# A change to a kernel

A Trainium2 kernel in raw Bass. Each change is traced through the code before it is run; then its result is given, and at the end why.

## The inputs

From the reference program:

~~~python
D_MODEL = 1024
BATCH = 1
SEQ = 512
DEPTH = 1
PLE_DIM = 256
MLA_HEADS = 4
QK_NOPE_DIM = 128
QK_ROPE_DIM = 64
QK_HEAD_DIM = QK_NOPE_DIM + QK_ROPE_DIM
V_HEAD_DIM = 128
Q_LORA_RANK = 256
KV_LORA_RANK = 128
ROPE_THETA = 10000.0
MLA_WIDTH = MLA_HEADS * V_HEAD_DIM
Q_BLOCK = 128
MLSTM_HEADS = 4
MLSTM_HEAD_DIM = 128
MLSTM_WIDTH = MLSTM_HEADS * MLSTM_HEAD_DIM
CONV_WIDTH = 4
CHUNK = 64
D_MIX = MLA_WIDTH + MLSTM_WIDTH
IN_SIZES = (Q_LORA_RANK, KV_LORA_RANK, QK_ROPE_DIM, MLSTM_WIDTH, MLSTM_WIDTH, MLSTM_WIDTH, MLSTM_WIDTH, MLSTM_HEADS, MLSTM_HEADS)
D_IN = sum(IN_SIZES)
D_FF = ((8 * D_MODEL + 3 * 256 - 1) // (3 * 256)) * 256
EPS = 1e-6
DIFF_HEADS = 4
DIFF_HEAD_DIM = 64
DIFF_WIDTH = DIFF_HEADS * 2 * DIFF_HEAD_DIM
FOX_HEADS = 8
FOX_HEAD_DIM = 64
FOX_WIDTH = FOX_HEADS * FOX_HEAD_DIM
MIX_WIDTH = DIFF_WIDTH + FOX_WIDTH
IN_COLS = 3 * DIFF_WIDTH + 3 * FOX_WIDTH + FOX_HEADS
D_FF_2 = 4 * D_MODEL
N_BUCKETS = 32
MAX_DISTANCE = 128
NEG = -1e30
def setup_inputs(seed=0):
    out = dict(first_inputs(seed))
    for name, value in second_inputs(seed + 1).items():
        if name != "x":
            out[name + "_2"] = value
    return out
def setup_inputs(seed=0):
    import zlib
    import numpy as np
    out = dict(_drawn_inputs(seed))
    spreads = {}
    factors = {'q_norm': 4.841,
     'kv_norm': 2.756,
     'conv_b': 14.835,
     'gate_bias_i': 200.0,
     'b_f_2': 48.032,
     'lam_q1_2': 200.0,
     'lam_k1_2': 4.229,
     'lam_q2_2': 120.336,
     'lam_k2_2': 21.592,
     'subln_g_2': 2.743,
     'mlstm_norm': 5.226}
    for name, (base, spread) in spreads.items():
        noise = np.random.default_rng([zlib.crc32(name.encode()), seed]).standard_normal(out[name].shape)
        drawn = base * np.exp(spread * noise) if base else spread * noise
        out[name] = __import__('jax').numpy.asarray(drawn.astype(out[name].dtype))
    for name, factor in factors.items():
        out[name] = (out[name] * factor).astype(out[name].dtype)
    return out
~~~

## The kernel

This version passes the check below. Parts that the changes do not touch are left out, as marked.

~~~python
import math
from contextlib import ExitStack
import numpy as np
import concourse.bass as bass
from concourse import mybir
F32 = mybir.dt.float32
F32R = mybir.dt.float32r
I32 = mybir.dt.int32
ALU = mybir.AluOpType
ACT = mybir.ActivationFunctionType
AXIS_X = mybir.AxisListType.X
P = 128
S = 512
ST = S // P
# ... lines 15 to 19 left out
ML_H, ML_D, ML_W, TAPS = 4, 128, 512, 4
# ... lines 21 to 45 left out
CONV = [f"m{c}{h}" for h in range(ML_H) for c in "qk"]
DENSE = [f"m{c}{h}" for h in range(ML_H) for c in "qko"[:2 + (h < 2)]] + ["mo2", "mo3"]
PHASES = [("mv", 4), ("rg", 1), ("cq0", 1), ("cq1", 1), ("ckv", 1)] + [(key, 1) for key in DENSE] + [
          ("exp0", 1), ("exp1", 1), ("exp2", 1), ("out1", KD), ("glu_rest", 2 * KF1 - 4), ("down1", 3 * KD), ("proj", 2), ("ple", KD),
          ("dq0", 1), ("dk0", 1), ("dv", 4), ("dq1", 1), ("dk1", 1), ("dq2", 1), ("dk2", 1), ("dq3", 1), ("dk3", 1),
          ("fq0", 1), ("fk0", 1), ("gates2", 1), ("fq1", 1), ("fk1", 1), ("fv", 4),
          ("fq2", 1), ("fk2", 1), ("fq3", 1), ("fk3", 1), ("out2a", KD // 2), ("out2b", KD // 2),
          ("up_0_rest", HALF2 - 4), ("down_0", 2 * KD), ("up_1", HALF2), ("down_1", 2 * KD)]
GROUP = 4
SLAB0, NSLABS = {}, 0
for _name, _n in PHASES:
    SLAB0[_name] = NSLABS
# ... lines 58 to 75 left out
NORMS = ([("attn_pre", KD, KD - 1), ("cq", 2, 0), ("ckv", 1, 0), ("ml", ML_H, 0)]
         + [("attn_post", KD, KD), ("attn_post_b", 2, 1), ("ffn_pre", KD, KD - 1), ("ffn_post", KD, KD + 1), ("pre_2", KD, KD - 1)]
         + [("df", DF_H, 0)]
         + [("post_2", KD, KD), ("post_2_b", 4, 3), ("mlp_pre_2", KD, KD - 1), ("mlp_post_2", KD, KD), ("mlp_post_2_b", 1, 0)])
NORM_NO, SQ0, ADD0, RSTD0 = {}, {}, {}, {}
_sq = _add = NRSTD = 0
for _n, (_name, _t, _a) in enumerate(NORMS):
    NORM_NO[_name], SQ0[_name], ADD0[_name] = _n, _sq, _add
    if _name.endswith("_b"):
        RSTD0[_name] = RSTD0[_name[:-2]]
    else:
        RSTD0[_name] = NRSTD
        NRSTD += _t if _name in ("ml", "df") else 1
# ... lines 89 to 101 left out
SPLITS = ([f"mv{t}" for t in range(ST)] + ["kpe0", "kpe1"] + CONV[0:2] + ["cq0", "cq1", "ckv"] + CONV[2:]
          + ["qpe0"] + [f"v{t}" for t in range(ST)] + ["kn0", "qn0", "kn1", "qn1", "qpe1", "kn2", "kn3", "qn2", "qn3"] + ["p0", "p1"]
          + ["dq0", "dk0"] + [f"bias{h}" for h in range(4)] + [f"dv{t}" for t in range(ST)]
          + ["dq1", "dk1", "dq2", "dk2", "dq3", "dk3", "fq0", "fk0", "fq1", "fk1"]
          + ["ncum"] + [f"fv{t}" for t in range(ST)] + ["fq2", "fk2", "fq3", "fk3"])
SPLIT_NO = {name: n for n, name in enumerate(SPLITS)}
ATTN = ["ml", "mla", "df", "fx"]
PASSES = {"first": ("ml", "mla"), "df": ("df",), "fx": ("fx",)}
HEADS = {"ml": ML_H, "mla": MLA_H, "df": DF_H, "fx": FX_H}
PER_UNIT = {"ml": (1, 1), "mla": (1, 1), "df": (2, 2), "fx": (1, 1)}
def units_of(g):
    return sum(HEADS[a] * ST for a in PASSES[g])
def unit_at(g, v):
    for a in PASSES[g]:
# ... lines 116 to 124 left out
EXPANSIONS = {0: "qpe0", 1: "qpe1", 3: "v0", 5: "v1", 7: "v2", 8: "v3", 10: "kn0", 11: "qn0", 13: "kn1", 14: "qn1",
              16: "qpe2", 17: "qpe3", 19: "kn2", 20: "kn3", 21: "qn2", 23: "qn3"}
EXPANDED = list(EXPANSIONS.values())
EXPANSION_SLAB = {key: ("exp0", "exp1", "exp2")[(key in ("kn0", "kn1", "kn2", "kn3", "qn0", "qn1")) + 2 * (key in ("qpe2", "qpe3", "qn2", "qn3"))]
                  for key in EXPANDED}
EXPANSION_BLOCK = {"qpe0": 0, "qpe1": 2, "v0": 4, "v1": 4, "v2": 4, "v3": 4, "kn0": 0, "kn1": 1, "kn2": 2, "kn3": 3, "qn0": 4, "qn1": 6,
                   "qpe2": 0, "qpe3": 2, "qn2": 4, "qn3": 6}
LAST_EXPANSION = ("v3", "kn3", "qn3")
ML_STAT, ML_SPREAD = 24, 26
GATE_TANH = {4: 2, 10: 3}
FILLS = {"first": ({step: (key, 0, KD) for step, key in EXPANSIONS.items()}
                   | {ML_STAT: ("mlstat", 0, KD)} | {ML_SPREAD + h: (f"mlnorm{h}", 0, KD) for h in range(ML_H)}
                   | {32: ("out1_0", 4, 6), 33: ("out1_0", 6, 8), 34: ("out1_1", 4, 6), 35: ("out1_1", 6, 8)}),
         "df": (halves("dk1", 0, 1) | halves("dq2", 2, 3) | halves("dk2", 4, 5) | halves("dq3", 6, 7) | halves("dk3", 8, 9)
# ... lines 139 to 145 stand in the diff
def fill_begun(a, step):
    f = FILLS[a].get(step)
    return f[0] if f and f[1] == 0 else None
def fill_ended(a, step):
    f = FILLS[a].get(step)
    return f[0] if f and f[2] == (KD // 2 if f[0][:2] == "oa" else KD) else None
PROJECTED = ["dq0", "dk0", "dq1", "dk1", "dq2", "dk2", "dq3", "dk3", "fq0", "fk0", "fq1", "fk1", "fq2", "fk2", "fq3", "fk3"]
SCORE0, EXP0, UNIT0, HEAD0 = {}, {}, {}, {}
_s = _e = _u = _h = 0
for _name in ATTN:
    SCORE0[_name], EXP0[_name], UNIT0[_name], HEAD0[_name] = _s, _e, _u, _h
    _s += HEADS[_name] * ST * PER_UNIT[_name][0]
    _e += HEADS[_name] * ST * PER_UNIT[_name][1]
    _u += HEADS[_name] * ST
    _h += HEADS[_name] if _name != "ml" else 0
# ... lines 161 to 167 stand in the diff
CONVERT_AHEAD = {1: 7, 2: 8, 3: 9, 5: 10, 7: 11, 9: 12}
CONVERT_BEFORE = {1: 7, 2: 8, 4: 9, 6: 10, 8: 11, 10: 12}
PAIR_START, PAIR_COLS = (0, 3 * P), 11 * P
MIX_HI, MIX_LO, SET = 0, 8, 16
QH, QL, KH, KL, VH, VL, BIAS = (SET + n for n in (0, 4, 8, 12, 16, 20, 12))
A_QPE, A_KPE_H, A_KPE_L = (SET + 25, SET + 29, SET + 8, SET + 12), SET + 27, SET + 28
# ... lines 174 to 180 stand in the diff
HALF = P // 2
def df_tiles(h):
    first = SET + 6 * (h % 2)
# ... lines 184 to 192 left out
    return (df_tiles(h) if key[0] == "d" else FX_TILES[h])[key[1]]
def low_tiles(key):
# ... lines 195 to 201 stand in the diff
def at(n, it, per):
    return it * per + n
def at_head(a, step, lag):
    first = 0
    for other in PASSES[a] if a in PASSES else PASSES["first"]:
# ... lines 207 to 209 left out
    h = (step - lag) // ST - first
    return h if step >= lag and (step - lag) % ST == 0 and 0 <= h < HEADS[a] else None
def first_turn(it):
    return isinstance(it, int) and it == 0
def plan_psum(sem):
    uses, freed = {}, {}
    def use(key, bank, full, free, turns=1, step=0):
        uses[key] = (bank, freed.get(bank), full)
        freed[bank] = (free[0], free[1] + (turns - 1) * step)
    def slab(name, n=0):
        return (sem.slab_used, SLAB0[name] + n + 1)
    def split(name):
        return (sem.operand_lo, SPLIT_NO[name] + 1)
# ... lines 223 to 226 left out
    def fill(key):
        own = SECOND_FILL_BANK if key in SECOND_FILLS else STAT_BANK
# ... lines 229 to 234 left out
        elif key in EXPANDED:
            n = EXPANDED.index(key)
            filled = slab(EXPANSION_SLAB[key]) if key in LAST_EXPANSION else (sem.expanded, sum(k not in LAST_EXPANSION for k in EXPANDED[:n + 1]))
            use(key, own, filled, (sem.rope_read, 2 + int(key[3])) if key[:3] == "qpe" else split(key))
# ... lines 239 to 242 left out
            filled = (sem.spread_ready, NORM_NO["ml"] + 1) if h == ML_H - 1 else (sem.ml_spread, h + 1)
# ... lines 244 to 246 left out
    def attention(g):
        for step in range(units_of(g) + LAG_TAIL[g]):
            if fill_begun(g, step) and fill_begun(g, step) not in SECOND_FILLS:
                fill(fill_begun(g, step))
        for v in range(units_of(g)):
            a, u = unit_at(g, v)
            per, _ = PER_UNIT[a]
            for j in range(per):
                n = SCORE0[a] + per * u + j
                free = (sem.gated, u + 1) if a == "ml" else (sem.exp_done, EXP0[a] + PER_UNIT[a][1] * u + j + 1)
                use(("score", a, u, j), SCORE_BANKS[a][(per * u + j) % len(SCORE_BANKS[a])], (sem.score_ready, n + 1), free)
            n = UNIT0[a] + u
            use(("pT", a, u), PT_BANKS[a][n % len(PT_BANKS[a])], (sem.pT_ready, n + 1), (sem.pT_lo, n + 1))
            if u % ST == ST - 1:
                n = HEAD0[a] + u // ST
                free = {"ml": (sem.ml_kept, u // ST + 1), "df": (sem.ctx_read, u // ST + 1),
                        "fx": (sem.ctx_summed, u // ST + 1) if u // ST < FX_H - 1 else (sem.mix_lo, FX_SPLIT[FX_H - 1] + 1)}
                use(("ctx", a, u // ST), CTX_BANKS[a][u // ST % len(CTX_BANKS[a])], (sem.ctx_ready, (UNIT0[a] + u + 1) // 2), free.get(a, (sem.mix_lo, n + 1)))
    def second_fills(g):
        for step in range(units_of(g) + LAG_TAIL[g]):
            if fill_begun(g, step) in SECOND_FILLS:
                fill(fill_begun(g, step))
    for t in range(ST):
        use(f"mv{t}", t, slab("mv", 3), split(f"mv{t}"))
# ... lines 271 to 275 left out
    for n, name in enumerate(DENSE):
# ... lines 277 to 279 left out
        taken = (sem.gate_in, int(name[2]) + 1) if name[1] == "o" else (sem.conv_in, CONV.index(name) + 1)
# ... lines 281 to 296 left out
        use(("first", "glu", i), i, (sem.group_done, 1), glu_free(i))
# ... lines 298 to 312 left out
    for t in range(ST):
        use(f"dv{t}", t, slab("dv", 3), split(f"dv{t}"))
    attention("df")
    n = NORM_NO["df"]
    use(("stat", "df"), STAT_BANK, (sem.stat_ready, n + 1), (sem.root_done, n + 1))
    for t in range(ST):
        use(f"fv{t}", (2, 6, 3, 4)[t], slab("fv", 3), split(f"fv{t}"))
    for h in range(DF_H):
        filled = (sem.spread_ready, n + 1) if h == DF_H - 1 else (sem.df_spread, h + 1)
        use(("spread", f"df{h}"), DF_SPREAD_BANKS[h], filled, (sem.head_normed, ML_H + h + 1))
    attention("fx")
    second_fills("fx")
# ... lines 325 to 337 left out
                use(("first", "up", i), (0, 1, 4, 5)[i], (sem.group_done, 2), (sem.relu_done, i + 1))
# ... lines 339 to 355 left out
        self.slab_lo = new("slab_lo")
# ... lines 357 to 367 left out
        self.sq_done = new("sq_done")
# ... lines 369 to 393 left out
        self.operand_lo = new("operand_lo")
        self.out_gate = new("out_gate")
# ... lines 396 to 398 left out
        self.exp_done = new("exp_done")
        self.gated = new("gated")
        self.probs_ready = new("probs_ready")
        self.pT_ready = new("pT_ready")
        self.pT_hi = new("pT_hi")
        self.pT_lo = new("pT_lo")
        self.ctx_ready = new("ctx_ready")
# ... lines 406 to 410 left out
        self.ml_kept = new("ml_kept")
# ... lines 412 to 468 left out
def build(nc, xT, pT_in, pos_in, cols_in, square_in, onehot_in, relb_in, stream, out):
    scratch = nc.dram_tensor("bias_rows", [DF_H, S], F32, kind="Internal").ap()
    decay_rows = nc.dram_tensor("decay_rows", [ML_H, S], F32, kind="Internal").ap()
    with ExitStack() as ctx:
        def sb(name, shape, dt):
            return ctx.enter_context(nc.sbuf_tensor(name, shape, dt))
# ... lines 475 to 480 left out
        early = nc.alloc_sbuf_tensor_at("early", [P, SET, S], F32, offset=arena_at + -arena_at % 32)
# ... lines 482 to 502 left out
        bank = [ctx.enter_context(nc.psum_tensor(f"bank{n}", [P, S], F32)) for n in range(8)]
# ... lines 504 to 511 left out
        sem = Semaphores(lambda name: ctx.enter_context(nc.semaphore(name)))
        uses = plan_psum(sem)
        aside_loaded = [ctx.enter_context(nc.semaphore(f"aside_loaded{n}")) for n in range(GROUP)]
        slab_loaded = [ctx.enter_context(nc.semaphore(f"slab_loaded{n}")) for n in range(2)]
        key_twice = [ctx.enter_context(nc.semaphore(f"key_twice{h}")) for h in range(DF_H)]
        fox_query_set = [ctx.enter_context(nc.semaphore(f"fox_query_set{p}")) for p in range(FX_H // 2)]
        fox_key_set = [ctx.enter_context(nc.semaphore(f"fox_key_set{p}")) for p in range(FX_H // 2)]
        fox_rows_set = [ctx.enter_context(nc.semaphore(f"fox_rows_set{h}")) for h in range(FX_H)]
        decay_loaded = [ctx.enter_context(nc.semaphore(f"decay_loaded{h}")) for h in range(ML_H)]
        x_loaded = [ctx.enter_context(nc.semaphore(f"x_loaded{k}")) for k in range(KD)]
        def full(eng, key, it=0, step=0):
            b, _, (filled, value) = uses[key]
            eng.wait_ge(filled, at(value, it, step))
            return bank[b]
# ... lines 526 to 535 left out
            if i == 1:
                return probsT[:, part, P:3 * P].rearrange("p (j q) -> p j q", q=P)
            return probsT[:, part, start:start + n * 2 * P].rearrange("p (j q) -> p j q", q=2 * P)[:, 0:i + 1, i % 2 * P:(i % 2 + 1) * P]
# ... lines 539 to 552 stand in the diff
        def aside(s, low):
            first = FIRST_AT + s % GROUP * 4 + 2 * low
            return arena[:, first:first + 2].rearrange("p t n -> p (t n)")
# ... lines 556 to 558 left out
        def decays(h):
            n = DECAYS[h]
            return early[:, n] if n < SET else arena[:, n].bitcast(F32)
# ... lines 562 to 581 left out
        block = ctx.enter_context(nc.Block())
        @block.sync
        def _(sp):
# ... lines 585 to 600 left out
            def twice(h):
                sp.wait_ge(sem.operand_lo, SPLIT_NO[f"dk{h}"] + 1)
# ... lines 603 to 606 left out
            def fox_query(p):
                sp.wait_ge(sem.operand_hi, SPLIT_NO[f"fq{p}"] + 1)
# ... lines 609 to 611 left out
            def fox_key(p):
                sp.wait_ge(sem.operand_hi, SPLIT_NO[f"fk{p}"] + 1)
# ... lines 614 to 616 left out
            def fox_rows():
                sp.wait_ge(sem.operand_lo, SPLIT_NO["ncum"] + 1)
# ... lines 619 to 630 left out
            load_aside("glu", SCORE0["df"])
# ... lines 632 to 648 left out
            load_aside("up", SCORE0["fx"] + FX_H * ST)
# ... lines 650 to 663 left out
        def _(pool):
# ... lines 665 to 667 left out
            def sum_of_squares(name):
                for k in range(1, KD):
                    pool.wait_ge(sem.sq_done, SQ0[name] + k + 1)
# ... lines 671 to 678 left out
            pool.wait_ge(sem.operand_lo, SPLIT_NO["ckv"] + 1)
            pool.wait_ge(sem.stat_ready, NORM_NO["ckv"] + 1)
            for h in range(ML_H):
                pool.dma_start(decays(h), decay_rows[h].partition_broadcast(P)).then_inc(decay_loaded[h], 16)
# ... lines 683 to 690 stand in the diff
            pool.dma_start(scratch, bias_rows).then_inc(sem.bias_stored, 16)
            pool.wait_ge(sem.bias_stored, 16)
# ... lines 693 to 703 left out
            def picked(p):
                pool.wait_ge(sem.operand_hi, SPLIT_NO[f"fq{p}"] + 1)
# ... lines 706 to 717 left out
        def _(pe):
            def claim(key):
                b, before, _ = uses[key]
                if before:
                    pe.wait_ge(*before)
                return bank[b]
# ... lines 724 to 746 left out
            def first_of_all(key):
# ... lines 748 to 754 left out
                for i in range(ST):
                    pe.matmul(bank[uses[f"{key}{i}"][0]][:, :], x_hi[i], lo, start=False, stop=False)
                pe.wait_ge(sem.u_lo, 1)
                for i in range(ST):
                    pe.matmul(bank[uses[f"{key}{i}"][0]][:, :], x_lo[i], hi, start=False, stop=False)
            def tokens(key, name, fresh=None, norm=None):
                for n in range(KD // 2):
# ... lines 762 to 764 left out
                    for k in (2 * n, 2 * n + 1):
# ... lines 766 to 769 left out
                        for i in range(ST):
                            o = claim(f"{key}{i}") if k == 0 else bank[uses[f"{key}{i}"][0]]
# ... lines 772 to 777 left out
            def group(keys, name, r):
                for n in range(KD // 2):
                    slot = arrived(name, n)
                    for k in (2 * n, 2 * n + 1):
                        u_ready(r, k)
                        for i, key in enumerate(keys):
                            o = claim(key) if k == 0 else bank[uses[key][0]]
                            last = three(o[:, :], slab(0, slot, (k % 2) * GROUP + i), gate_u(k), k == 0, k == KD - 1)
                    last.then_inc(sem.slab_used, 1)
            def group_by_parts(keys, name, r, between):
                for c, part_ in enumerate(PARTS):
                    for k in range(KD):
# ... lines 790 to 793 left out
                        for i, key in enumerate(keys):
                            o = claim(key) if c == 0 and k == 0 else bank[uses[key][0]]
# ... lines 796 to 803 left out
            def stat(name):
                o = claim(("stat", name))
                if name == "cq":
                    pe.wait_ge(sem.sq_done, SQ0[name] + 2)
# ... lines 808 to 815 left out
                if "post" in name or not ADDS[name]:
                    pe.wait_ge(sem.sq_done, SQ0[name] + SQUARES[name])
# ... lines 818 to 830 left out
            def projection(key, first=0, end=KD):
                if first == 0:
                    claim(key)
                slot, o = arrived(key), bank[uses[key][0]]
# ... lines 835 to 838 left out
            def fx_fill(key, first, end):
# ... lines 840 to 843 left out
                if m == 0 and first == 0:
                    pe.wait_ge(sem.mix_lo, HEAD0["df"] + DF_H)
                if first == 0:
                    claim(key)
                o, slot = bank[uses[key][0]], arrived("out2a", m // 2)
# ... lines 849 to 867 left out
            def attention(g, score, values, fill=projection):
                units, unit0 = units_of(g), UNIT0[PASSES[g][0]]
                for step in range(units + LAG_TAIL[g]):
                    v = step - LAG_T[g]
                    if 0 <= v < units:
# ... lines 873 to 875 left out
                        if a == "ml":
                            pe.wait_ge(sem.gated, n + 1)
                        else:
                            pe.wait_ge(sem.probs_ready, unit0 + v + 1 - ML_H * ST)
# ... lines 880 to 882 left out
                        last.then_inc(sem.pT_ready, 1)
# ... lines 884 to 886 left out
                    v = step - LAG_PV[g]
                    if 0 <= v < units and v % 2:
                        a, n = unit_at(g, v)
                        h, i = n // ST, n % ST
# ... lines 891 to 896 stand in the diff
                        if a == "fx" and h < FX_H - 1:
                            both_parts(both, alone, h, i).then_inc(sem.ctx_ready, 1)
                            if step in FILLS[g]:
# ... lines 900 to 923 left out
            for n in range(WARM):
                pe.matmul(bank[STAT_BANK][:, :], warm.to_broadcast([P, P]), warm.to_broadcast([P, S]), start=True, stop=True)
# ... lines 926 to 953 left out
            def ml_score(n, h, i):
                w = (i + 1) * P
                o = claim(("score", "ml", n, 0))
                if i == 0:
                    pe.wait_ge(sem.operand_lo, SPLIT_NO[CONV[2 * h + 1]] + 1)
                three(o[:, 0:w], pair(QH + h, QL + h, cols_=slice(i * P, w)), pair(KH + h, KL + h, cols_=slice(0, w)),
                      True, True).then_inc(sem.score_ready, 1)
            def head_stats(name, squares, done):
                o = claim(("stat", name))
                for h in range(4):
                    pe.wait_ge(sem.sq_done, SQ0[name] + h + 1)
# ... lines 965 to 975 left out
            def expansion(key):
                name, first = EXPANSION_SLAB[key], EXPANSION_BLOCK[key]
                slot = arrived(name)
                if key[0] == "q":
                    pe.wait_ge(sem.operand_lo, SPLIT_NO["cq1"] + 1)
                    last = features(key, slot, first, [rank(0), rank(1)])
                else:
                    pe.wait_ge(sem.operand_lo, SPLIT_NO["ckv"] + 1)
# ... lines 984 to 989 left out
            def first_fill(key, first, end):
# ... lines 991 to 993 left out
                    head_stats("ml", lambda h: early[:, ML_SQ[h]], sem.ml_stat)
                elif key[:6] == "mlnorm":
                    if key == "mlnorm0":
                        pe.wait_ge(sem.rstd_done, NORM_NO["ml"] + 1)
                    head_spread("ml", int(key[6]), sem.ml_spread)
                elif key[:4] == "out1":
# ... lines 1000 to 1005 left out
                    o = bank[uses[("out1", m, 0)][0]]
# ... lines 1007 to 1010 left out
            def mla_score(n, h, i):
                w = (i + 1) * P
                o = claim(("score", "mla", n, 0))
                if n == 0:
                    pe.wait_ge(sem.square_cast, 1)
                if i == 0:
                    pe.wait_ge(sem.operand_lo, SPLIT_NO[f"qn{h}"] + 1)
# ... lines 1018 to 1092 left out
            pe.wait_ge(sem.operand_lo, SPLIT_NO["p1"] + 1)
# ... lines 1094 to 1119 left out
            def df_score(n, h, i):
                w = (i + 1) * P
                if n == 0:
                    pe.wait_ge(sem.operand_lo, SPLIT_NO["bias3"] + 1)
                if i == 0:
                    pe.wait_ge(sem.operand_lo, SPLIT_NO[f"dk{h}"] + 1)
# ... lines 1126 to 1136 left out
            def df_stats():
                head_stats("df", lambda h: t(SQ + h % 2), sem.df_stat)
            def df_spreads():
                pe.wait_ge(sem.rstd_done, NORM_NO["df"] + 1)
                for h in range(DF_H):
                    head_spread("df", h, sem.df_spread)
# ... lines 1143 to 1154 left out
            def fx_score(n, h, i):
# ... lines 1156 to 1158 left out
                if i == 0:
                    pe.wait_ge(sem.operand_lo, SPLIT_NO[f"fk{p}"] + 1)
# ... lines 1161 to 1196 left out
            for half in range(2):
# ... lines 1198 to 1218 left out
                def down(it, tiles_=range(2), half=half):
                    for i in tiles_:
                        o = None
                        for n in range(2):
                            slot = arrived(f"down_{half}", 2 * i + n, it, 4)
                            if n == 0:
                                key = ("down", half, i)
                                free = sem.half_copied if half == 0 else sem.half_added
                                o = claim(key) if first_turn(it) else bank[uses[key][0]]
# ... lines 1228 to 1255 left out
            pe.wait_ge(sem.sq_done, SQ0["mlp_post_2_b"] + 1)
# ... lines 1257 to 1261 left out
        def _(act):
# ... lines 1263 to 1288 left out
            def square_into(name, k, src):
# ... lines 1290 to 1298 left out
                nc.scalar.activation(dst, src, ACT.Square).then_inc(sem.sq_done, 1)
# ... lines 1300 to 1313 left out
            def pre_hi_by_parts(r, name, norm, gain, between, begun=0):
                for c, part_ in enumerate(PARTS):
                    for k in range(KD):
# ... lines 1317 to 1319 left out
                        if c:
                            nc.scalar.activation(t(k), h_sb[:, k], ACT.Square).then_inc(sem.sq_done, 1)
# ... lines 1322 to 1328 left out
            def attention(g, softmax, head, filled=None, convert=None, contexts=None):
                units, unit0 = units_of(g), UNIT0[PASSES[g][0]]
                for step in range(units + LAG_TAIL[g]):
                    if contexts:
                        contexts(step)
                    key = fill_ended(g, step - 1)
                    if g != "first":
                        head(step)
                        if key and key[:2] == "oa":
                            filled(key)
# ... lines 1339 to 1348 stand in the diff
                    if key and filled and g == "first":
                        filled(key)
                    v = step - LAG_T[g]
                    if 0 <= v < units:
# ... lines 1353 to 1355 left out
                        if unit0 + v >= 4:
                            act.wait_ge(sem.ctx_ready, (unit0 + v) // 2 - 1)
# ... lines 1358 to 1370 left out
            def softmax_exp(a):
                def run(n, h, i, j):
                    e = EXP0[a] + PER_UNIT[a][1] * n + j
                    w = (i + 1) * P
                    act.wait_ge(sem.negmax_done, e - ML_H * ST + 1)
                    o = bank[uses[("score", a, n, j)][0]]
                    nc.scalar.activation(tiles[:, PROB + exp_slot(a, n, j), 0:w], o[:, 0:w], ACT.Exp, bias=negmax[:, e:e + 1],
                                         accum_out=rowsum[:, e:e + 1]).then_inc(sem.exp_done, 1)
# ... lines 1379 to 1399 left out
            def rank_square(n):
                act.wait_ge(sem.rank_copied, n + 1)
                nc.scalar.activation(early[:, RANK_SQ[n]], early[:, RANK_RAW[n]], ACT.Square).then_inc(sem.sq_done, 1)
# ... lines 1403 to 1410 left out
            def convolved(n):
# ... lines 1412 to 1416 left out
                operand_hi(CONV[n], ar((KH if keys else QH) + h), acc, ML_SCALE if keys else 1.0)
# ... lines 1418 to 1421 left out
            for i, name in enumerate(DENSE):
# ... lines 1423 to 1431 left out
                n = CONV.index(name)
# ... lines 1433 to 1439 left out
                if n >= 2:
                    act.wait_ge(sem.operand_lo, SPLIT_NO[CONV[n - 2]] + 1)
# ... lines 1442 to 1463 left out
                    nc.scalar.activation(all_roots, all_roots, ACT.Sqrt).then_inc(sem.root_done, 1)
            def ml_exp(n, h, i, j):
# ... lines 1466 to 1473 stand in the diff
                nc.scalar.activation(tiles[:, e, w - P:w], early[:, DECAYS_MASKED[h], w - P:w], ACT.Exp, bias=bias).then_inc(sem.exp_done, 1)
            def mla_head(step):
                h = at_head("mla", step, LAG_HEAD["mla"])
                if h is not None:
                    nc.scalar.activation(ar(MIX_HI + h), full(act, ("ctx", "mla", h))[:, :], ACT.Copy).then_inc(sem.mix_hi, 1)
            def first_contexts(step):
# ... lines 1480 to 1486 stand in the diff
                if step in ROTARY_SPLIT:
                    n = ROTARY_SPLIT[step]
# ... lines 1489 to 1500 left out
            def first_convert(step):
                if step in FIRST_CONVERT:
                    slab_hi(SLAB0[FIRST_CONVERT[step]])
                elif step == SECOND_OUT:
                    out_hi(OUT1, 1)
            attention("first", {"ml": ml_exp, "mla": softmax_exp("mla")}, first_head, first_filled, first_convert, first_contexts)
            def copy_and_square(name, norm, slabs, it):
                for i in range(2):
# ... lines 1509 to 1514 left out
                    nc.scalar.activation(t(SQ + i), o[:, :], ACT.Square).then_inc(sem.sq_done, 1)
                    nc.scalar.activation(tiles[:, m], o[:, :], ACT.Copy).then_inc(sem.out_copied, 1)
            nc.scalar.activation(root_table[:, :], col("one"), ACT.Sqrt)
            def out1(m, c, part_):
# ... lines 1519 to 1521 left out
                nc.scalar.activation(tiles[:, SQ + m % 2, part_], o[:, part_], ACT.Square).then_inc(sem.sq_done, 1)
# ... lines 1523 to 1596 left out
            def next_hi(k):
                act.wait_ge(sem.h_done, H0["ple"] + k + 1)
                nc.scalar.activation(u_hi[:, k], h_sb[:, k], ACT.Copy, scale=col("ln_attn_pre_2", k)).then_inc(sem.u_hi, 1)
                nc.scalar.activation(t(k), h_sb[:, k], ACT.Square).then_inc(sem.sq_done, 1)
# ... lines 1601 to 1656 left out
            for h in range(DF_H):
# ... lines 1658 to 1660 left out
                nc.scalar.activation(t(SQ + h % 2), kept[:, h], ACT.Square).then_inc(sem.sq_done, 1)
# ... lines 1662 to 1683 left out
            def fx_head(step):
                h = at_head("fx", step, LAG_HEAD["fx"])
                if h == FX_H - 1:
                    own = fx_split_rows(h)
                    nc.scalar.activation(arena[own, MIX_HI + 4 + h // 2], full(act, ("ctx", "fx", h))[head_rows(0), :], ACT.Copy).then_inc(sem.mix_hi, 1)
# ... lines 1689 to 1700 left out
            def ob(m, c, part_):
# ... lines 1702 to 1704 left out
                nc.scalar.activation(tiles[:, SQ + m % 2, part_], tiles[:, m, part_], ACT.Square).then_inc(sem.sq_done, 1)
            def late_ob(m):
                act.wait_ge(sem.out_summed, m + 1 + KD // 2)
                act.wait_ge(sem.ssum_done, ADD0["post_2_b"] + max(m - 5, 0))
                nc.scalar.activation(tiles[:, SQ + m % 2, LATE], tiles[:, m, LATE], ACT.Square).then_inc(sem.sq_done, 1)
# ... lines 1710 to 1736 left out
            for half in range(2):
# ... lines 1738 to 1751 left out
                def down(it, tiles_=range(2), half=half):
                    for i in tiles_:
# ... lines 1754 to 1759 left out
                        else:
# ... lines 1761 to 1765 left out
                            nc.scalar.activation(t(SQ + i), tiles[:, m], ACT.Square).then_inc(sem.sq_done, 1)
# ... lines 1767 to 1771 left out
            for c, (name, part_) in enumerate((("mlp_post_2", EARLY), ("mlp_post_2_b", LATE))):
                act.wait_ge(sem.half_added, KD + c)
                act.wait_ge(sem.ssum_done, ADD0["mlp_post_2"] + KD - 1)
                nc.scalar.activation(tiles[:, SQ + 1, part_], tiles[:, KD - 1, part_], ACT.Square).then_inc(sem.sq_done, 1)
# ... lines 1776 to 1780 left out
        def _(dve):
# ... lines 1782 to 1794 left out
            def slab_lo(s, it=0, step=0):
                s += 1
                if isinstance(it, int) and at(s, it, step) >= NSLABS:
                    return
                dve.wait_ge(sem.slab_hi, at(s + 1, it, step))
                low(w_lo[:, s % 2], raw[:, s % 2], w_hi[:, s % 2]).then_inc(sem.slab_lo, 1)
# ... lines 1801 to 1805 left out
            def operand_lo(name, dst, src, hi, scale=1.0):
                dve.wait_ge(sem.operand_hi, SPLIT_NO[name] + 1)
                low(dst, src, hi, scale).then_inc(sem.operand_lo, 1)
            def stacked_lo(name, hi, lo, src, scale, swap):
                dve.wait_ge(sem.operand_hi, SPLIT_NO[name] + 1)
# ... lines 1811 to 1813 left out
                ins.then_inc(sem.operand_lo, 1)
            def split_bank(name, hi, lo, scale=1.0):
                operand_lo(name, ar(lo), bank[uses[name][0]][:, :], ar(hi), scale)
# ... lines 1817 to 1819 left out
            def add_square(name, k, it=0, step=0, before=0):
                dve.wait_ge(sem.sq_done, at(SQ0[name] + k + 1, it, step))
# ... lines 1822 to 1824 left out
            def add_part(name, n, m, part_):
                dve.wait_ge(sem.sq_done, SQ0[name] + n + 1)
                dve.wait_ge(sem.ssum_done, ADD0[name] + n + (not name.endswith("_b")))
                tt(tiles[:, SSUM, part_], tiles[:, SSUM, part_], tiles[:, SQ + m % 2, part_], ALU.add).then_inc(sem.ssum_done, 1)
            def add_all(name, first=1, end=KD):
                for k in range(first, end):
                    dve.wait_ge(sem.sq_done, SQ0[name] + k + 1)
# ... lines 1832 to 1837 left out
            def inverse_root(name):
                n = RSTD0[name]
                dve.wait_ge(sem.root_done, NORM_NO[name] + 1)
                if name not in ("ml", "df"):
# ... lines 1842 to 1917 left out
                        lower(k - 1)
                    lower(KD - 1)
            def attention(g, normalise, maxima, head, taken, split=None, convert=None, contexts=None):
                units, unit0 = units_of(g), UNIT0[PASSES[g][0]]
                for step in range(units + LAG_TAIL[g]):
                    if contexts:
                        contexts(step)
                    key = fill_ended(g, step - 1)
                    if g != "first":
                        head(step)
                        if key:
# ... lines 1929 to 1933 left out
                    v = step - LAG_LO[g]
                    if 0 <= v < units:
                        a, n = unit_at(g, v)
                        w = (v % ST + 1) * P
                        dve.wait_ge(sem.pT_hi, unit0 + v + 1)
                        low(transposed(1, v % ST), by_key_tile(bank[uses[("pT", a, n)][0]], w),
                            transposed(0, v % ST)).then_inc(sem.pT_lo, 1)
                    if key and g == "first" and taken:
                        taken(key)
                    if step < units:
# ... lines 1944 to 1951 stand in the diff
                    elif key and key[:2] == "oa":
                        if int(key[2]) % 2 == 0:
# ... lines 1954 to 1958 left out
            def row_maxima(a):
                per = PER_UNIT[a][1]
                def run(step):
                    w = (step % ST + 1) * P
                    for j in range(per):
                        e = EXP0[a] + per * step + j
# ... lines 1965 to 1968 left out
            def softmax(a, normalise):
                per = PER_UNIT[a][1]
                def run(v):
                    e = EXP0[a] + per * v
                    dve.wait_ge(sem.exp_done, e + per)
# ... lines 1974 to 2047 left out
            for n in range(2):
                operand_lo(f"kpe{n}", arena[n * ROPE:(n + 1) * ROPE, A_KPE_L], tiles[low_rows, TMP], arena[low_rows, A_KPE_H])
# ... lines 2050 to 2056 left out
            dve.wait_ge(sem.operand_lo, SPLIT_NO["kpe1"] + 1)
            link(nc.vector.tensor_tensor_scan(m, r, r, 0.0, ALU.max, ALU.max))
            tt(bm, m, a, ALU.add).then_inc(sem.gate_scanned, 1)
            def convolved(n):
                h, keys = n // 2, n % 2
                dve.wait_ge(sem.conv_silu, n + 1)
                operand_lo(CONV[n], ar((KL if keys else QL) + h), conv_tile(n), ar((KH if keys else QH) + h), ML_SCALE if keys else 1.0)
# ... lines 2064 to 2075 left out
            for i, name in enumerate(DENSE):
# ... lines 2077 to 2083 left out
                n = CONV.index(name)
                h = n % 2 * ML_H + n // 2
                acc, o = conv_tile(n), conv_input(n)
                z = full(dve, CONV[n])
# ... lines 2088 to 2106 left out
                elif n == 2:
                    for k, name in enumerate(("cq0", "cq1", "ckv")):
                        operand_lo(name, ar(RANK_LOW[k]), early[:, RANK_RAW[k]], ar(RANK[k]))
            dve.wait_ge(sem.gate_cols_done, 1)
            def qpe_taken(key):
                n, swapped = divmod(int(key[3]), 2)
                if not swapped:
                    dve.wait_ge(sem.operand_lo, SPLIT_NO["qpe0" if n else "kpe1"] + 1)
# ... lines 2115 to 2127 left out
            def first_split(key):
                if key[0] == "v":
                    operand_lo(key, u_lo[:, int(key[1])], bank[uses[key][0]][:, :], u_hi[:, int(key[1])])
                elif key[:2] == "kn":
                    operand_lo(key, u_lo[:, 4 + int(key[2])], bank[uses[key][0]][:, :], u_hi[:, 4 + int(key[2])])
                elif key[:2] == "qn":
                    split_bank(key, QH + int(key[2]), QL + int(key[2]), MLA_SCALE)
            def ml_gate(v):
                h, i = v // ST, v % ST
                w = (i + 1) * P
# ... lines 2138 to 2145 stand in the diff
            def mix_low(n, r, tile, src):
                dve.wait_ge(sem.mix_hi, n + 1)
                low(arena[r, MIX_LO + tile], src, arena[r, MIX_HI + tile]).then_inc(sem.mix_lo, 1)
# ... lines 2149 to 2154 left out
            def mla_head(step):
                h = at_head("mla", step, LAG_HEAD["mla"])
                if h is not None:
                    mix_low(HEAD0["mla"] + h, slice(0, P), h, bank[uses[("ctx", "mla", h)][0]][:, :])
            guard = neg_m[:, 0:ML_H * ST]
            def ml_guard():
                dve.wait_ge(sem.least_done, 1)
                dve.wait_ge(sem.gated, ML_H * ST)
                dve.wait_ge(sem.exp_done, EXP0["ml"] + ML_H * ST)
                by_head = guard.rearrange("p (h i) -> p h i", i=ST)
                sums = rowsum[:, EXP0["ml"]:EXP0["ml"] + ML_H * ST].rearrange("p (h i) -> p h i", i=ST)
                least = exp_m[:, :].rearrange("p (i h) -> p h i", h=ML_H)
                link(stt(by_head, sums, -1.0, least, ALU.mult, ALU.max))
                link(stt(by_head, by_head, SMALLEST, sums, ALU.max, ALU.max))
                link(stt(guard, guard, EPS, guard, ALU.mult, ALU.mult))
# ... lines 2170 to 2185 stand in the diff
                if 0 <= h < ML_H:
                    dve.wait_ge(sem.ml_hi, h + 1)
                    low(ar(MIX_LO + 4 + h), t(TMP + h % 2), ar(MIX_HI + 4 + h)).then_inc(sem.ml_lo, 1)
# ... lines 2189 to 2197 stand in the diff
            def sum_squares(name, norm, slabs, it):
                for i in range(2):
                    for n in range(slabs):
# ... lines 2201 to 2255 left out
            for k in range(2):
                operand_lo(f"p{k}", u_lo[:, 6 + k], t(TMP + k), u_hi[:, 6 + k])
# ... lines 2258 to 2307 left out
            def projected(key):
                n = PROJECTED.index(key)
                o = full(dve, key)
                if n:
                    dve.wait_ge(sem.operand_lo, SPLIT_NO[PROJECTED[n - 1]] + 1)
                tt(t(TMP), o[:, :], t(RSTD), ALU.mult).then_inc(sem.projected, 1)
            def projected_lo(key):
                scale = {"dq": DF_SCALE, "fq": FX_SCALE}.get(key[:2], 1.0)
# ... lines 2316 to 2323 left out
            for b in range(DF_H):
                operand_lo(f"bias{b}", bias_tile(1, b), tiles[:, MO + b, 0:BIAS_W], bias_tile(0, b))
# ... lines 2326 to 2332 left out
                p0, p1 = (tiles[:, PROB + exp_slot("df", v, j), 0:w] for j in range(2))
# ... lines 2334 to 2354 left out
            dve.wait_ge(sem.ctx_ready, UNIT0["fx"] // 2)
# ... lines 2356 to 2368 left out
            dve.wait_ge(sem.operand_hi, SPLIT_NO["ncum"] + 1)
            low(forget_rows[GATE_F_ROW:GATE_F_ROW + FX_H, :], f, forget_rows[rows, :])
            low(forget_rows[HALF + GATE_F_ROW:HALF + GATE_F_ROW + FX_H, :], f, forget_rows[rows, :]).then_inc(sem.operand_lo, 1)
# ... lines 2372 to 2377 left out
            for h in range(DF_H):
                mix_low(HEAD0["df"] + h, slice(0, P), h, t(TMP + h % 2))
                if h + 2 < DF_H:
                    dve.wait_ge(sem.mix_lo, HEAD0["df"] + h + 1)
# ... lines 2382 to 2543 left out
    o, first = each_tile(i["w_out"], 0, D), by_group(np.concatenate(gate_up[:GROUP], axis=1))
# ... lines 2545 to 2562 left out
    first = by_group(i["w_up_2"])
# ... lines 2564 to 2566 left out
        first = GROUP * P if half == 0 else FF2 // 2
# ... lines 2568 to 2628 left out
~~~

## The check

Each version is built for the chip and then run in the instruction-level simulator with its race detector on. The run must end, and the outputs must be finite and agree with the reference within bounds. A version can fail by a data race, a semaphore race, a deadlock, NaN or inf, wrong values, a read of memory that it has not written, or a refusal by the build. The simulator fills memory that was never written with NaN and refuses most reads of bytes that still belong to an earlier tile.

## Change 1, to the kernel above

~~~diff
--- before.py
+++ after.py
@@ -139,7 +139,7 @@
                 | halves("fq0", 10, 11) | halves("fk0", 12, 13) | halves("gates2", 14, 15) | halves("fq1", 16, 17) | halves("fk1", 18, 19)),
          "fx": (quarters("fq2", 0) | quarters("fk2", 4) | quarters("fq3", 8) | quarters("fk3", 12)
                 | eighth(0, 16) | eighth(1, 18) | eighth(2, 20) | eighth(3, 23) | eighth(4, 25) | eighth(5, 28) | eighth(6, 31) | eighth(7, 34))}
-FIRST_CONVERT = {3: "exp0", 9: "exp1", 22: "exp2"}
+FIRST_CONVERT = {5: "exp0", 10: "exp1", 22: "exp2"}
 ROTARY_SPLIT = {3: 0, 19: 1}
 SECOND_OUT = 24
 ASIDE_HI, ASIDE_LO = 34, 35
@@ -161,7 +161,7 @@
 NEXP = _e
 FX_SPLIT = {1: HEAD0["fx"], 3: HEAD0["fx"] + 1, 5: HEAD0["fx"] + 2, 6: HEAD0["fx"] + 3, 7: HEAD0["fx"] + 4}
 LAG_EXP, LAG_NORM = 1, 2
-LAG_T, LAG_LO, LAG_PV = ({g: lag + (g == "fx") for g in PASSES} for lag in (3, 4, 5))
+LAG_T, LAG_LO, LAG_PV = ({g: lag + (g != "df") for g in PASSES} for lag in (3, 4, 5))
 LAG_HEAD = {a: LAG_PV[g] + ST for g in PASSES for a in PASSES[g]}
 LAG_TAIL = {g: LAG_PV[g] + 1 for g in PASSES}
 DF_SPREAD_BANKS = (0, 1, 5, 7)
@@ -174,7 +174,7 @@
 RANK, RANK_LOW = (0, 1, 2), (8, 9, 10)
 RANK_RAW, RANK_SQ = (4, 5, 6), (12, 13, 14)
 ML_KEPT, ML_SQ = (4, 5, 6, 7), (12, 13, 14, 11)
-DECAYS, DECAYS_MASKED = (6, 14, SET + 24, SET + 26), (4, 13, 5, 3)
+DECAYS, DECAYS_MASKED = (6, 14, SET + 24, SET + 26), (4, 13, 3, 11)
 POS, TURNS = 15, 7
 SIN, COS = POS, TURNS
 ARENA = SET + 30
@@ -195,7 +195,7 @@
     h = int(key[2])
     return (df_tiles(h) if key[0] == "d" else FX_TILES[h])["low"]
 PROB, MO, TMP, SSUM, SQ, RSTD, NTILES = 0, 4, 8, 10, 11, 13, 14
-SECOND_FILL_BANK, SECOND_FILLS = 6, ("qpe3", "kn3", "qn3", "mlnorm0", "mlnorm2", "fk2", "fk3", "oa1", "oa3", "oa5", "oa7")
+SECOND_FILL_BANK, SECOND_FILLS = 6, ("qpe1", "v1", "v3", "qn0", "qn1", "qpe3", "kn3", "qn3", "mlnorm0", "mlnorm2", "fk2", "fk3", "oa1", "oa3", "oa5", "oa7")
 PT_BANKS, STAT_BANK = {"ml": (3, 4), "mla": (3, 4), "df": (3, 4), "fx": (2, 3, 4)}, 7
 SCORE_BANKS = {"ml": (2, 0, 1), "mla": (0, 1, 2), "df": (0, 1, 2, 6), "fx": (0, 1)}
 CTX_BANKS = {"ml": (5,), "mla": (5,), "df": (5,), "fx": (5,)}
@@ -539,14 +539,10 @@
         def by_key_tile(o, w):
             return o[:, 0:w].rearrange("p (j q) -> p j q", q=P)
         def prob_slot(a, v):
-            if a == "ml":
-                return (2 * v + 1) % 4
             if a == "df":
                 return (2 * v) % 8
             return v % 4
         def exp_slot(a, v, j):
-            if a == "ml":
-                return (2 * v) % 4
             if a == "df":
                 return (2 * v + j) % 8
             return v % 4
@@ -683,8 +679,8 @@
             pool.wait_ge(sem.square_loaded, 16)
             for h in range(ML_H):
                 pool.wait_ge(decay_loaded[h], 16)
-                if h == ML_H - 1:
-                    pool.wait_ge(sem.operand_lo, SPLIT_NO[CONV[6]] + 1)
+                if h >= 2:
+                    pool.wait_ge(sem.operand_lo, SPLIT_NO[CONV[4 + h]] + 1)
                 nc.gpsimd.tensor_tensor(early[:, DECAYS_MASKED[h]].rearrange("p (i k) -> p i k", k=P), decays(h).rearrange("p (i k) -> p i k", k=P),
                                         square[:, 1:2].to_broadcast([P, ST, P]), ALU.add).then_inc(sem.decay_masked, 1)
             pool.wait_ge(sem.bias_near, 1)
@@ -891,6 +887,9 @@
                         b, before, _ = uses[("ctx", a, h)]
                         if i == 1 and before:
                             pe.wait_ge(*before)
+                        squared = {"ml": h, "mla": ML_H * (h == 0)}.get(a, 0)
+                        if i == 1 and squared:
+                            pe.wait_ge(sem.sq_done, SQ0["ml"] + squared)
                         pe.wait_ge(sem.pT_lo, unit0 + v + 1)
                         rows = head_rows(0) if a == "fx" and h == FX_H - 1 else slice(0, P)
                         both, alone = bank[b][rows, (i - 1) * P:(i + 1) * P], bank[b][rows, i * P:(i + 1) * P]
@@ -1339,10 +1338,7 @@
                     v = step - LAG_EXP
                     if 0 <= v < units:
                         a, n = unit_at(g, v)
-                        if a == "mla" and n < 4:
-                            act.wait_ge(sem.gated, ML_H * ST - (n == 0))
-                            act.wait_ge(sem.pT_ready, unit0 + ML_H * ST - (n < 3))
-                        elif a != "ml" and n >= 4:
+                        if v >= 4:
                             act.wait_ge(sem.pT_ready, unit0 + v - 4 + 1)
                         for j in range(PER_UNIT[a][1]):
                             softmax[a](n, n // ST, n % ST, j)
@@ -1466,8 +1462,6 @@
                 w = (i + 1) * P
                 if i == 0:
                     act.wait_ge(sem.decay_masked, h + 1)
-                if n >= 2:
-                    act.wait_ge(sem.gated, n - 1)
                 bias, e = neg_m[:, i * ML_H + h:i * ML_H + h + 1], PROB + exp_slot("ml", n, 0)
                 if i:
                     nc.scalar.activation(tiles[:, e, 0:w - P], decays(h)[:, 0:w - P], ACT.Exp, bias=bias)
@@ -1480,7 +1474,7 @@
                 h = at_head("ml", step, LAG_HEAD["ml"])
                 if h is not None:
                     if h:
-                        act.wait_ge(sem.exp_done, EXP0["ml"] + 2 * ST)
+                        act.wait_ge(sem.exp_done, EXP0["ml"] + (4 if h == ML_H - 1 else 2) * ST)
                     nc.scalar.activation(early[:, ML_SQ[h]], full(act, ("ctx", "ml", h))[:, :], ACT.Square).then_inc(sem.sq_done, 1)
                 mla_head(step)
             def first_head(step):
@@ -1944,8 +1938,9 @@
                         a, n = unit_at(g, step)
                         if a in maxima:
                             maxima[a](n)
-                    if key and split:
-                        split(key)
+                    split_key = fill_ended(g, step - 2) if g == "first" else key
+                    if split_key and split:
+                        split(split_key)
                     key = fill_begun(g, step - (g != "first"))
                     if convert:
                         convert(step)
@@ -2138,8 +2133,6 @@
                 e = EXP0["ml"] + v
                 o = full(dve, ("score", "ml", v, 0))
                 dve.wait_ge(sem.exp_done, e + 1)
-                if v >= 2:
-                    dve.wait_ge(sem.pT_ready, UNIT0["ml"] + v - 1)
                 p = tiles[:, PROB + prob_slot("ml", v), 0:w]
                 stt(p, o[:, 0:w], 1.0, tiles[:, PROB + exp_slot("ml", v, 0), 0:w], ALU.mult, ALU.mult,
                     accum_out=rowsum[:, e:e + 1]).then_inc(sem.gated, 1)
@@ -2170,16 +2163,15 @@
             def first_contexts(step):
                 h = at_head("ml", step, LAG_HEAD["ml"])
                 if h is not None:
-                    dve.wait_ge(sem.sq_done, SQ0["ml"] + h + 1)
+                    o = full(dve, ("ctx", "ml", h))
                     dve.wait_ge(sem.out_gate, h + 1)
-                    o = bank[uses["ctx", "ml", h][0]]
                     stt(early[:, ML_KEPT[h]], o[:, :], col("mlstm_norm", h), t(MO + h), ALU.mult, ALU.mult).then_inc(sem.ml_kept, 1)
                 mla_head(step)
             def first_head(step):
                 if step == ML_STAT - 3:
                     ml_guard()
-                if step in ROTARY_SPLIT:
-                    n = ROTARY_SPLIT[step]
+                if step - 1 in ROTARY_SPLIT:
+                    n = ROTARY_SPLIT[step - 1]
                     both = A_QPE[2 * n:2 * n + 2]
                     stacked_lo(f"qpe{n}", both, both, t(TMP), MLA_SCALE, swap=True)
                 h = step - ML_SPREAD - 2
@@ -2189,9 +2181,9 @@
                 if step == ASIDE_LO:
                     aside_lo(FIRST["glu"][0])
             def first_convert(step):
-                if step in FIRST_CONVERT:
-                    slab_lo(SLAB0[FIRST_CONVERT[step]])
-                elif step == SECOND_OUT:
+                if step - 1 in FIRST_CONVERT:
+                    slab_lo(SLAB0[FIRST_CONVERT[step - 1]])
+                elif step - 1 == SECOND_OUT:
                     out_lo(OUT1, 1)
             attention("first", {"ml": ml_gate, "mla": softmax("mla", one_softmax("mla"))}, {"mla": row_maxima("mla")}, first_head, first_taken,
                       first_split, first_convert, first_contexts)
~~~

### Trace

1. The diff in order.
- `FIRST_CONVERT` moves exp0 from 3 to 5 and exp1 from 9 to 10.
- `LAG_T, LAG_LO, LAG_PV` for "first" become 4, 5, 6, so `LAG_HEAD` is 10 and `LAG_TAIL` 7.
- `DECAYS_MASKED` becomes early tiles (4, 13, 3, 11).
- qpe1, v1, v3, qn0, qn1 join the fills on bank 6.
- `prob_slot` and `exp_slot` for "ml" become `v % 4`, so the gate works in place.
- Pool waits on `CONV[4 + h]` for h >= 2.
- PE gains an `sq_done` wait before a new context.
- The ACT exp wait becomes one `pT_ready` rule, and the `gated` wait in `ml_exp` goes.
- The `ML_SQ` wait becomes 16 exps for the last head.
- DVE splits, the rotary split, slab lows and `out_lo` move one step later.
- `ml_gate` loses its `pT_ready` wait.
- The DVE read of the ml context waits on `ctx_ready` instead of `sq_done`.

2. Slots. Can exp v overwrite a slot still being read? Exp 4 writes slot 0 after `pT_ready` >= 1, and the transpose of unit 0 increments it after PE waited `gated` >= 1. So exp 0, gate 0 and transpose 0 all precede exp 4. Middle, v = 16 (mla n = 0): slot 0, waits for 13, which is unit 12's transpose, the last user of slot 0. Last, v = 31: slot 3, waits for 28. The removed `gated` and `pT_ready` waits are covered, since input and output are now the same tile. The gate waits `exp_done` e + 1, and its output aliases its input exactly, element for element. For df and fx, n equals v, so their waits are as before.

3. Liveness of that rule. Exp v is at ACT step v + 1; transpose v - 4 is at PE step v, after gate v - 4 on DVE, whose lag is 2. Nothing here waits on a later step.

4. Transposed operands. ACT waits `ctx_ready >= (unit0 + v) // 2 - 1`. At v = 16 that is 7, the pair 12, 13, issued by PE at step 13 + 6 = 19, while ACT is at step 20. At v = 4 it is 1, the pair 0, 1, at PE step 7, while ACT is at step 8. The pT banks (3, 4) are reused at v + 2, PE step v + 6, after `pT_lo` at DVE step v + 5. Tail: the last PV is step 37, the last head is 10 + 28 = 38, and the loop runs 0 to 38. All are reached.

5. Masked decays. Who else owns tiles 3 and 11? Tile 3 keeps its old wait, `CONV[6]`, now for h = 2; tile 11 waits for `CONV[7]`, the last convolution split. The definition of `conv_tile` is left out. `ML_SQ[3]` is tile 11 too: ACT writes it at step 22 after `exp_done` >= 16, so every exp reading mask 3 is complete. `ML_SQ[1]` is 13, behind 8 exps, which covers mask 1. `ML_KEPT[0]` is 4: DVE has by then passed gates that waited on head 0's exps. `ML_KEPT[2]` is 6, `DECAYS[0]`, behind the same exps. `ML_KEPT[3]` is 7, the table used by the rotation, whose last DVE use is at step 17 against a write at 22.

6. Split order on `operand_lo`, which is counted. DVE steps: qpe0 at 4, v0 5, v1 7, v2 9, v3 10, kn0 12, qn0 13, kn1 15, qn1 16, qpe1 20, kn2 21, kn3 22, qn2 23, qn3 25. That is the order of `SPLITS`. ACT halves come one step earlier in the same order. Head 2 of mla needs qn2 at PE step 24, available from DVE step 23. TMP is rewritten by qpe2 at step 17, after qpe0's split at 4.

7. Fill banks. Bank 7: qpe0, v0, v2, kn0, kn1, qpe2, kn2, qn2. Bank 6: qpe1, v1, v3, qn0, qn1, qpe3, kn3, qn3. v3 (PE step 8) needs v1's split at DVE 7; kn0 (10) needs v2 at 9; qpe3 (17) needs qn1 at 16. Does qn2 at step 21 deadlock on kn2's split, DVE step 21? Before that split DVE needs row maxima of score 21. The transposes stand first in the PE step and the PV block later; the score call and fill order are in left-out lines. The shift only bites if the fill came before the score, which the printed lines do not show. kn2's high half is at ACT step 20, with no need of PE step 21.

8. Could the early claim of bank 6 at step 1 stall? Its earlier user is a dense product, whose bank numbers are left out; its release is `gate_in` or `conv_in`. `GATE_TANH` acts at steps 4 and 10, but whether it reads PSUM or the copy in MO is not printed. `gate_in` is named like `conv_in`, an intake; no printed line shows a stall.

9. Slabs. exp1's halves are made at ACT 5 and DVE 6, first used at PE 10. exp2's at 10 and 11, after the last exp0 use (v3, PE 8), first used at 16. The slab after exp2 at 22 and 23, after kn3 at PE 20. `out_lo` at 25 precedes the out1 fills at 32.

10. Context bank 5. `free` for ml names only `ml_kept`, which formerly implied ACT's Square, because DVE waited `sq_done`. Now PE waits both: ml head 1 waits `SQ0["ml"] + 1`, head 3 waits + 3, mla head 0 waits + 4. That closes write against read. Square h is at ACT step 4h + 10, the next PV at PE step 4h + 11, so no cycle forms. `mlstat` at step 24 still finds the fourth square, from ACT 22, by its own wait.

11. Is the pair of reads itself ordered? ACT reads bank 5 through `full(act, ("ctx", "ml", h))` and DVE through `full(dve, ...)`; both start on the same count, and nothing orders them. Two reads change no data, so they are not a data race in the ordinary sense. The Trainium skill's page "PSUM — Partial Sum Buffer" states that ScalarE and VectorE reads of one bank and quadrant at the same time raise a collision on silicon. The check is the simulator with its race detector; whether that reports two reads is not settled by the printed code. This is the one real exposure.

12. Weighing. Slots, early tiles, split counts, banks and slabs close with margins of a step or on explicit waits. The riskiest new access is the simultaneous read of bank 5; PE's added `sq_done` wait protects the data, so values stay right, and only a detector counting read pairs would object (B). Next come left-out orders in steps 7 and 8 (D). The forecast is a pass, with a substantial reserve for B.

Verdict before the run: it passes the check (chance of passing: 63 in 100).

### Result

The version failed with a data race.

~~~text
PsumBankConflict: PSUM bank conflict (core 0): DVE READ(bank5) and the earlier Activation READ(bank5) both use PSUM bank 5, partitions 0-31, and nothing orders them: the earlier instruction is Activation instruction #120 and engine DVE is only synchronized with Activation instructions through #116.
Prior Instruction I-6449 : ACT Activation wait:S[ctx_ready]>=2 out=[dt.float32@early_50_set+6144:[[8192, 128], [1, 512]]] in=[dt.float32@bank5_set:[[512, 128], [1, 512]], 0, 1, 0] func=ActivationFunctionType.Square  update:S[sq_done]++1
Current Instruction I-8396 : DVE TensorScalarPtr wait:S[out_gate]>=1 out=[dt.float32@early_50_set+2048:[[8192, 128], [1, 512]]] in=[dt.float32@bank5_set:[[512, 128], [1, 512]], dt.float32@cols_set+67:[[134, 128], [1, 1]], dt.float32@tiles_set+2048:[[7168, 128], [1, 512]]] op0=AluOpType.mult reverse0=False op1=AluOpType.mult reverse1=False apply_transpose=False is_tensor_scalar_addr=False is_scalar_tensor_tensor=True is_tensor_tensor_scan=False negate_second_output=False  update:S[ml_kept]++1
~~~

## Trying a fix

Step 11 found it. For `h = 0`, Activation #120, the Square into early tile 12 after `ctx_ready` >= 2, and DVE's gated product into tile 4 both read bank5. DVE, synchronized only through #116, needs the Square's own `sq_done` count; PE's added wait cannot order the readers.

~~~diff
--- before.py
+++ after.py
@@ -2165,4 +2165,5 @@
                 if h is not None:
                     o = full(dve, ("ctx", "ml", h))
+                    dve.wait_ge(sem.sq_done, SQ0["ml"] + h + 1)
                     dve.wait_ge(sem.out_gate, h + 1)
                     stt(early[:, ML_KEPT[h]], o[:, :], col("mlstm_norm", h), t(MO + h), ALU.mult, ALU.mult).then_inc(sem.ml_kept, 1)
~~~

DVE now reads each ml context only after ACT's Square of the same head, for all four heads. Square h stands at ACT step 4h + 10 and needs PE's pair from step 4h + 9 and earlier exps, so no cycle forms. The mla pair is already ordered by `mix_hi`. The remaining risk is a hidden fault in left-out lines: `conv_tile` against the moved masks, or the fill order on bank 6. Chance of passing: 77 in 100.

The patched version passed the check.

The run confirms that ordering DVE's read behind the Square clears the conflict for all four ml heads; the patched version was not run on a chip. The patch cures the fault. It gives up the overlap of the two reads, which bank 5 does not allow. Two waits are now spare but harmless: the `ctx_ready` wait in DVE's `full`, and PE's `squared` wait, which `ml_kept` implies again.

## Why change 1 failed

Two engines may not use one PSUM bank and quadrant at once, reads against reads included; the rule comes from the message and from the Trainium skill's page on PSUM. Before the change, DVE's `sq_done` wait protected this read. `full` gives both engines the same producer count, and `out_gate` does not stand behind the Square.

A chip would likely be harmed too (not run): the page reports such read pairs, issued so that the two streams overlap, colliding on 20 of 20 executes, and colliding readers mostly get wrong data.

The trace in hindsight. Step 11 found the exact pair and cited the right page, then let it go: "Two reads change no data, so they are not a data race in the ordinary sense" is its argument, and it left the detector's view unsettled. The removed `sq_done` line, which ordered these two reads in the passing kernel, pointed to the fault.

Step 12 is false where it says that under PE's wait "values stay right" and that "only a detector counting read pairs would object". By the skill's PSUM page, colliding reads mostly return wrong data, on top of raising the error. PE's wait orders only the next context's write behind the Square.

The counts in steps 2, 4, 6 and 10 agree with the printed code on recount. The possible stalls left open in steps 7 and 8 did not occur: the patched version keeps those fill banks and its run ended.

To carry over. When a change replaces a wait between two engines that read the same PSUM bank with a wait on their common producer, check that some semaphore still orders the two reads; on one bank and quadrant, read against read is a conflict.
